# A change to a kernel

A Trainium2 kernel in raw Bass. Each change is traced through the code before it is run; then its result is given, and at the end why.

## The inputs

From the reference program:

~~~python
D_MODEL = 1024
BATCH = 1
SEQ = 256
DEPTH = 2
CTX_LEN = 256
GRID_W = 64
N_MIXERS = 2
N_LAYERS_A = (DEPTH + 1) // 2
N_LAYERS_B = DEPTH // 2
BRANCH_WIDTH = D_MODEL
DA_HEAD_DIM = 64
DA_HEADS = BRANCH_WIDTH // (2 * DA_HEAD_DIM)
DA_QK_WIDTH = DA_HEADS * 2 * DA_HEAD_DIM
DA_IN_WIDTH = 2 * DA_QK_WIDTH + 2 * BRANCH_WIDTH
GQ_HEAD_DIM = 128
GQ_HEADS = BRANCH_WIDTH // GQ_HEAD_DIM
GQ_KV_HEADS = 2
GQ_Q_WIDTH = GQ_HEADS * GQ_HEAD_DIM
GQ_KV_WIDTH = GQ_KV_HEADS * GQ_HEAD_DIM
GQ_IN_WIDTH = GQ_Q_WIDTH + 2 * GQ_KV_WIDTH + BRANCH_WIDTH
ROPE_THETA = 10000.0
Q_BLOCK = 128
NORM_EPS = 1e-6
DEPTH_2 = 1
CHUNK = 64
HEAD_DIM = 64
MIX_WIDTH = D_MODEL
A_WIDTH = MIX_WIDTH // 2
B_WIDTH = MIX_WIDTH - A_WIDTH
A_HEADS = A_WIDTH // HEAD_DIM
B_HEADS = B_WIDTH // HEAD_DIM
KV_LATENT = 128
IDX_HEADS = 4
IDX_DIM = 32
TOPK_MAX = 256
NUM_BUCKETS = 32
MAX_DISTANCE = 128
ROPE_BASE = 10000.0
RMS_EPS = 1e-6
GN_EPS = 1e-5
IN_WIDTH = sum(IN_SIZES)
_drawn_inputs = setup_inputs
def setup_inputs(seed=0):
    out = dict(first_inputs(seed))
    for name, value in second_inputs(seed + 1).items():
        if name != "x":
            out[name + "_2"] = value
    return out
def setup_inputs(seed=0):
    import zlib
    import numpy as np
    out = dict(_drawn_inputs(seed))
    spreads = {}
    factors = {'b_qk_g': 3.729,
     'q_norm_w_2': 8.0,
     'k_norm_w_2': 8.0,
     'kv_norm_w_2': 8.0,
     'rel_bias_2': 14.674,
     'ret_gn_w_2': 103.063,
     'ret_gn_b_2': 93.225,
     'norm2_w_2': 13.773}
    for name, (base, spread) in spreads.items():
        noise = np.random.default_rng([zlib.crc32(name.encode()), seed]).standard_normal(out[name].shape)
        drawn = base * np.exp(spread * noise) if base else spread * noise
        out[name] = __import__('jax').numpy.asarray(drawn.astype(out[name].dtype))
    for name, factor in factors.items():
        out[name] = (out[name] * factor).astype(out[name].dtype)
    return out
~~~

## The kernel

This version passes the check below. Parts that the changes do not touch are left out, as marked.

~~~python
import math
from contextlib import ExitStack
import concourse.bass as bass
from concourse import mybir
F32 = mybir.dt.float32
F32R = mybir.dt.float32r
ALU = mybir.AluOpType
ACTF = mybir.ActivationFunctionType
AX_X = mybir.AxisListType.X
P = 128
D = 1024
KT = D // P
XT = 2
NT = 4
COLS = 512
HALF_KT = 4
RING = 3
RAW = 6
HEADS = 8
# ... lines 20 to 29 left out
C_SILU, C_PRE, C_ADAB, C_KV, C_SUB, N_COLS = 0, 16, 32, 80, 81, 82
FIRST, SECOND = range(HALF_KT), range(HALF_KT, KT)
class Sequence:
    def __init__(self, moved):
        self.moved, self.count, self.last = moved, {}, None
    def note(self, ins, sem):
        self.count[sem.name] = self.count.get(sem.name, 0) + 1
        self.last = (sem, self.count[sem.name])
    def freed(self, ins, name):
        self.last = self.moved(name)
# ... lines 40 to 48 left out
def loads_plan():
    def both(stage, c):
        return [(stage, c, h) for h in range(2)]
    plan = []
    for c in range(8):
        plan += both("in0", c)
        for t in range(NT):
            if (c, t) in BESIDE_IN0:
# ... lines 57 to 62 stand in the diff
            if stage == "in1" and c < 2:
                plan += both("ada1", 4 + c)
    for j in range(FFN_STEPS):
        plan += [("gu", j, 0), ("gu", j, 1)]
        if j > 0:
            plan.append(("down", j - 1, 0))
    plan.append(("down", FFN_STEPS - 1, 0))
    return plan
GEMM_CHUNKS = {"ada0": 4, "in0": 8, "ada0g": 2, "ada1": 6, "out0": 2, "in1": 5, "out1": 2, "in2": 6, "out2": 2}
def sparse_keys(t):
    return (t + 1) * P
def gemm_tiles(stage, chunk):
    if stage.startswith("ada"):
        return [0]
    if stage == "out0":
# ... lines 78 to 83 left out
STEPS0 = [(n // HEADS + XT * light, n % HEADS) for n in range(XT * HEADS) for light in range(2)]
TILES0 = [0, 2, 1, 3]
FEATURE_TILES = {"turn_o0": TILES0, "turn_o1": [0, 1], "turn_o2": [0, 1], "norm2": [0, 1], "norm3": [0, 1]}
BY_TILE = [(0, 0), (1, 0), (0, 1), (1, 1)]
# ... lines 88 to 93 stand in the diff
RESTS_BESIDE1 = {5: 0, 6: 1, 7: 0, 9: 1, 10: 0, 13: 1, 15: 0}
GATED_BESIDE1 = {4: (3, 0), 8: (3, 1), 11: (4, 0), 15: (4, 1)}
def banks_plan():
    order = {b: [] for b in range(8)}
    place = {}
    def put(name, bank):
        place[name] = (bank, len(order[bank]))
        order[bank].append(name)
# ... lines 102 to 109 left out
    def norm(stage, ks=range(KT)):
        for k in ks:
            put((stage, k), 2 + k % 4)
    def to_feature(stage, tiles):
        for n, t in enumerate(tiles):
# ... lines 115 to 162 left out
    for pair in range(HALF_KT):
# ... lines 164 to 221 left out
    for j in range(FFN_STEPS):
        for t in range(XT):
            put(("gu", j, t), 4 + (t if j > 1 else j))
            put(("turn_h", j, t), 6 + t)
    return place
# ... lines 227 to 233 stand in the diff
    with ctx:
        def sb(name, shape, dt=F32):
            return ctx.enter_context(nc.sbuf_tensor(name, shape, dt))
        def sem(name):
            return ctx.enter_context(nc.semaphore(name))
        with ExitStack() as parts:
            rest_k = parts.enter_context(nc.sbuf_tensor("rest_k", [P, HEADS, NT * P], F32R))
            act_hi = parts.enter_context(nc.sbuf_tensor("act_hi", [P, KT, NT * P], F32R))
            act_lo = parts.enter_context(nc.sbuf_tensor("act_lo", [P, KT, NT * P], F32R))
            w_lo = parts.enter_context(nc.sbuf_tensor("w_lo", [P, RAW, 2048], F32R))
            parts.enter_context(nc.sbuf_tensor("w_hi_place", [P, RING, 2048], F32R))
            round_q = parts.enter_context(nc.sbuf_tensor("round_q", [P, HEADS, NT * P], F32R))
            round_k = parts.enter_context(nc.sbuf_tensor("round_k", [P, HEADS, NT * P], F32R))
            round_v = parts.enter_context(nc.sbuf_tensor("round_v", [P, NT, D], F32R))
            rest_q = parts.enter_context(nc.sbuf_tensor("rest_q", [P, NT * HEADS, P], F32R))
# ... lines 249 to 251 left out
        raw = sb("raw", [P, RAW, 2048])
        w_hi = sb("w_hi", [P, RING, 2048], F32R)
        qT = sb("qT", [P, HEADS, NT * P])
        kT = sb("kT", [P, HEADS, NT * P])
        vbuf = sb("vbuf", [P, NT, D])
        zbuf = sb("zbuf", [P, NT, D])
# ... lines 258 to 320 left out
        psum = ctx.enter_context(nc.psum_tensor("psum", [P, 8, COLS], F32))
        toep_dram = nc.dram_tensor("toep_scratch", (HEADS, COLS), F32, kind="Internal").ap()
        landed = [sem(f"raw_landed{i}") for i in range(RAW)]
# ... lines 324 to 326 left out
        full = [sem(f"bank{b}_full") for b in range(8)]
# ... lines 328 to 354 left out
        s_qc, s_qx, s_again = sem("context_features_rounded"), sem("x_features_rounded"), sem("x_and_ctx_again")
        s_rot0, s_rest0 = sem("x_features_rotated"), sem("x_features_rest")
        s_idle, s_blockhi, s_blocklo = sem("idle_operands_ready"), sem("first_blocks_rounded"), sem("first_blocks_rest")
        s_hi0, s_f0, s_lo0 = sem("first_hi_ready"), sem("first_features_copied"), sem("first_lo_ready")
# ... lines 359 to 364 stand in the diff
            return gate0[:, s, c * COLS:(c + 1) * COLS]
        def mod_rows(l, c):
            if l == 0:
# ... lines 368 to 375 left out
        ss_post = {("out0", t): 12 + 2 * t for t in range(NT)}
        ss_post.update({("out1", t): 20 + 2 * t for t in range(XT)})
        ss_lat, ss_ka = 24, 26
        def half_src(stage, c, h):
            rows = slice(h * HALF_KT * P, (h + 1) * HALF_KT * P)
            def cut(w, lo, n):
                return w[rows, lo:lo + n].rearrange("(k p) n -> p k n", p=P)
            if stage == "ada0g":
# ... lines 384 to 390 left out
            if stage in ("out0", "out1"):
# ... lines 392 to 401 left out
        def half_size(key):
            stage, c, _ = key
            return HALF_KT * IN2[c][1] if stage == "in2" else 2048
        def half_width(key):
            stage, c, _ = key
            return IN2[c][1] if stage == "in2" else D if stage == "down" else COLS
        def as_blocks(g, buf, at):
            key = halves[g]
# ... lines 410 to 422 left out
        def split_parts(g):
            key = halves[g]
            at, size = load_no[key] % RAW, half_size(key)
            if key not in ASIDE:
                return [(w_hi[:, slots[g], 0:size], raw[:, at, 0:size], w_lo[:, at, 0:size])]
            parts = []
            for i, buf in enumerate((act_hi, act_lo)):
                r = slice(i * 1024, (i + 1) * 1024)
                parts.append((buf[:, HALF_KT:KT, XT * P:], raw[:, at, r].rearrange("p (k n) -> p k n", k=HALF_KT),
                              w_lo[:, at, r].rearrange("p (k n) -> p k n", k=HALF_KT)))
            return parts
        def raw_view(n):
            return raw[:, n % RAW, 0:half_size(loads[n])].rearrange("p (k n) -> p k n", n=half_width(loads[n]))
        ada0_bufs = [buf.rearrange("p (q k n) -> p q k n", q=2, k=HALF_KT)[:, q]
                     for buf in (act_hi_f32[:], kT[:].rearrange("p h n -> p (h n)"),
                                 vbuf[:].rearrange("p t n -> p (t n)"), qT[:].rearrange("p h n -> p (h n)"))
# ... lines 439 to 441 left out
        for g, (stage, c, h) in enumerate(halves):
# ... lines 443 to 445 left out
            elif h == 0:
                firsts += 1
                released[g] = (s_wused, firsts)
            else:
                key = (stage, c, 1) if stage == "gu" else (stage, c, gemm_tiles(stage, c)[-1])
                b, n = place[key]
                released[g] = (full[b], n + 1)
        slots, slot_free, last_in, in_ring = [], [], {}, 0
        for g, key in enumerate(halves):
            slots.append(RING if key in ASIDE else in_ring % RING)
            in_ring += key not in ASIDE
            last = last_in.get(slots[g])
            b, n = place[("in1", 2, NT - 1)]
            slot_free.append(released[last] if last is not None else (full[b], n + 1) if key in ASIDE else None)
            last_in[slots[g]] = g
        landed_at, n_landed = {}, [0] * RAW
        for n, (stage, c, h) in enumerate(loads):
            n_landed[n % RAW] += 32 if stage == "gu" else 16
# ... lines 464 to 470 stand in the diff
            elif h == 0:
                firsts += 1
                emptied[n] = (s_adaused, firsts)
            else:
                b, at = place[(stage, c, 0)]
                emptied[n] = (full[b], at + 1)
# ... lines 477 to 479 left out
        for key, width in ([(("norm0", t), 1) for t in range(NT)]
# ... lines 481 to 488 left out
            pow_at[key] = (len(pows), n, width)
            pows.append((n, width))
            n += width
# ... lines 492 to 497 stand in the diff
            def load(dst, src, s):
                sp.dma_start(dst, src).then_inc(s, 16)
            def stream(n):
                if n >= RAW:
                    sp.wait_ge(*emptied[n - RAW])
                dst = raw_view(n)
                parts = half_src(*loads[n])
                if len(parts) == 1:
                    sp.dma_start(dst, parts[0]).then_inc(landed[n % RAW], 16)
                else:
                    for i, part in enumerate(parts):
                        sp.dma_start(dst[:, :, i * FFN_COLS:(i + 1) * FFN_COLS], part).then_inc(landed[n % RAW], 16)
            def modulation(c):
                for h in range(2):
# ... lines 512 to 517 stand in the diff
            modulation(0)
            stream(0)
            for t in range(XT):
                load(xs[:, XT + t, :], a["ctx"][0, t * P:(t + 1) * P, :], s_ctxin)
# ... lines 522 to 525 left out
            for n in range(2, RAW):
                stream(n)
            for n in range(RAW, len(loads)):
                if loads[n] == ("ada1", 1, 0):
                    b, at = place[("ada0", 1, 0)]
                    sp.wait_ge(full[b], at + 1)
                    for h in range(2):
                        load(gate_place[h], half_src("ada0g", 0, h)[0], s_gatein)
                if loads[n] == ("out0", 1, 0):
                    b, at = place[("s0", NT * HEADS - 1, 1)]
                    sp.wait_ge(full[b], at + 1)
                    for t in range(NT):
                        src = a["x"] if t < XT else a["ctx"]
                        load(xs[:, t, :], src[0, (t % XT) * P:(t % XT + 1) * P, :], s_again)
                    load(k_flat[:, 0:D], a["ada_b"][0, 2 * D:3 * D].partition_broadcast(P), s_par1)
# ... lines 541 to 543 left out
                if loads[n] == ("out1", 0, 0):
                    sp.wait_ge(s_res, NT)
                    load(gain2, a["norm1_w_2"][0].partition_broadcast(P), s_gain2)
                if loads[n] == ("gu", 0, 0):
                    b, at = place[("ret_s", HEADS - 1)]
                    sp.wait_ge(full[b], at + 1)
                    load(gain3, a["norm2_w_2"][0].partition_broadcast(P), s_gain3)
                if loads[n] == ("in2", 0, 0):
                    b, at = place[("pv1", XT * HEADS - 1)]
                    sp.wait_ge(full[b], at + 1)
                    load(onehot, a["k_onehot"], s_onehot)
                if loads[n] == ("in2", 3, 0):
                    b, at = place[("bias",)]
                    sp.wait_ge(free[b], at + 1)
                    sp.dma_start(toep_dram, toep).then_inc(s_toepw, 16)
                if loads[n] == ("in2", 5, 0):
                    sp.wait_ge(s_xn, xn_base["norm2"] + XT)
                    load(decay, a["k_decay"], s_par2)
                    sp.wait_ge(s_toepw, 16)
                    load(gn_wb[:, 0, :], a["ret_gn_w_2"][0].partition_broadcast(P), s_par2)
                    load(gn_wb[:, 1, :], a["ret_gn_b_2"][0].partition_broadcast(P), s_par2)
# ... lines 565 to 570 stand in the diff
                    r = slice(c * COLS, (c + 1) * COLS)
                    sp.wait_ge(s_outr, 2 * t + c + 1)
                    sp.dma_start(out[0, t * P:(t + 1) * P, r], xs[:, t, r]).then_inc(s_store, 16)
            sp.wait_ge(s_store, 32 * XT)
        def bank_full(name):
            return full[place[name][0]]
        def bank_free(name):
            return free[place[name][0]]
        def finished(name):
            b, n = place[name]
            return full[b], n + 1
# ... lines 582 to 584 left out
        def tile_cols(t, n=1):
            return slice(t * P, (t + n) * P)
        def features1(stage, k):
            return sc[:, 4 + k % 4, 0:XT * P] if stage == "norm1" else v_flat[:, 2048 + XT * P * (k % 4):2048 + XT * P * (k % 4 + 1)]
# ... lines 589 to 599 stand in the diff
            n = 2 * (2 * c + s)
            return [round_q[:, n + i, :] for i in range(2)]
        def query_rstd(p):
# ... lines 603 to 605 left out
        def queries1(h, t):
            return [round_q[:, h, tile_cols(XT * rest + t)] for rest in range(2)]
        def keys1(h, cols1):
            return [round_k[:, h, cols1], round_v[:, h, COLS + cols1.start:COLS + cols1.stop]]
        def turned1(c, t):
            if c < 2:
                return [b for b in queries1(slice(4 * c, 4 * c + 4), t)] + [float(P) ** -0.5]
            return keys1(slice(0, 2), tile_cols(t)) + [1.0]
# ... lines 614 to 621 left out
        for stage, count in (("turn_o0", 8), ("norm1", 8), ("norm1c", 8), ("turn_o1", 4), ("norm2", 4),
                             ("turn_o2", 4), ("norm3", 4), ("hidden", 2 * FFN_STEPS)):
# ... lines 624 to 626 left out
        act_of = {"in0": "norm0", "out0": "turn_o0", "in1": "norm1", "out1": "turn_o1", "in2": "norm2",
# ... lines 628 to 644 left out
        def _(pe):
            def begin(name):
                b, n = place[name]
                if n:
                    pe.wait_ge(free[b], n)
                return psum[:, b, :]
            def act_ready(stage, c, t, k):
                src = act_of[stage]
# ... lines 653 to 659 left out
                elif src in act_base:
                    if t == 0:
                        pe.wait_ge(s_act, act_base[src] + k + 1)
                elif k % HALF_KT == 0:
                    pe.wait_ge(*moved((src, t, k // HALF_KT)))
            def gemm_unit(stage, c, t, ks=range(KT)):
# ... lines 666 to 669 left out
                for k in ks:
# ... lines 671 to 675 left out
                    hi, lo = hi_block(g0 + h, kk), lo_block(g0 + h, kk)
                    if stage == "in0" and c in BY_FEATURES:
# ... lines 678 to 682 left out
                        elif k == KT - 1:
                            mm.then_inc(bank_full(name), 1)
# ... lines 685 to 691 left out
                    if k == HALF_KT - 1 and t == (gemm_tiles(stage, c)[-1] if stage != "gu" else XT - 1):
# ... lines 693 to 713 left out
            def mod_columns(l, c):
                rows = mod_rows(l, c)
# ... lines 716 to 722 left out
            def gate_row(l, s, c):
# ... lines 724 to 731 left out
                hi, lo = gate_parts(s, c)
                pe.matmul(o, ones[:], hi, start=True, stop=False)
                pe.matmul(o, ones[:], lo, start=False, stop=True).then_inc(bank_full(name), 1)
            def norm(stage, ks=range(KT)):
# ... lines 736 to 740 left out
                if stage == "norm1c":
                    for k in ks:
# ... lines 743 to 746 left out
                        if k % 2:
                            mm.then_inc(bank_full(name), 1)
                    return
                for k in ks:
# ... lines 751 to 753 left out
                    mm.then_inc(bank_full((stage, k)), 1)
            def norm_tile(stage, t):
                pe.wait_ge(s_xn, xn_base[stage] + t + 1)
                for h in range(2):
# ... lines 758 to 761 left out
                    mm.then_inc(bank_full((stage, t, h)), 1)
            def to_feature(stage, tiles, src, parts=(0, 1)):
                for t in tiles:
                    pe.wait_ge(s_tok, tok_base[stage] + feature_no(stage, t) + 1)
                    for h in parts:
# ... lines 767 to 771 left out
                        mm.then_inc(bank_full((stage, t, h)), 1)
            def turn(name, blocks=4):
# ... lines 774 to 777 left out
                mm.then_inc(bank_full(name), 1)
            def turn_probs(name, src, blocks):
# ... lines 780 to 782 left out
                mm.then_inc(bank_full(name), 1)
# ... lines 784 to 791 left out
            pe.transpose(o[:, 0:16], vecs[0:16, :], ident[0:16, 0:16]).then_inc(bank_full(("silu",)), 1)
            stay_awake(1, 6)
            pe.wait_ge(s_cst, 1)
            def norm0_part(n, s):
# ... lines 796 to 801 left out
                mm.then_inc(bank_full(name), 1)
# ... lines 803 to 807 left out
            pe.transpose(o[:, 0:N_COLS], vecs[0:N_COLS, :], ident[0:N_COLS, 0:N_COLS]).then_inc(bank_full(("cols",)), 1)
# ... lines 809 to 832 left out
                        gemm_unit("in0", 0, t, ks=range(2 * n, 2 * n + 2))
            for t in range(XT):
                gemm_unit("in0", 0, t, ks=range(6, KT))
            def scores0(p):
# ... lines 837 to 851 stand in the diff
                    gemm_unit("in0", c, t, ks=range(KT) if c else range(6, KT))
                if (c, t) in BESIDE_IN0:
                    for h in range(2):
# ... lines 855 to 857 left out
                if (c, t) == (5, 2):
                    pe.wait_ge(s_rest0, len(units0))
                    scores0(0)
                    scores0(1)
            def values0(p):
                t, h = STEPS0[p]
                blocks = NT if t < XT else XT
                pe.wait_ge(*moved(("t0", p)))
                o = begin(("pv0", p))
# ... lines 867 to 870 left out
                mm.then_inc(bank_full(("pv0", p)), 1)
            for p in range(NT * HEADS):
                pe.wait_ge(s_comb, p + 1)
                turn_probs(("t0", p), sc[:, 4 + p % 2, :], XT if STEPS0[p][0] >= XT else NT)
# ... lines 875 to 921 left out
            def scores1(p):
# ... lines 923 to 928 left out
                pe.matmul(o, q_lo, k_hi, start=False, stop=True).then_inc(bank_full(("s1", p)), 1)
            def values1(p):
# ... lines 931 to 937 left out
                mm.then_inc(bank_full(("pv1", p)), 1)
# ... lines 939 to 978 left out
            def index_dots(t):
                for i in range(4):
                    rows = slice(32 * i, 32 * i + 32)
# ... lines 982 to 1031 left out
            def scores2(t, *steps):
# ... lines 1033 to 1035 left out
                for p, e in o:
                    rows = slice(64 * e, 64 * e + 64)
# ... lines 1038 to 1116 left out
            def down(j, tiles=range(XT)):
# ... lines 1118 to 1120 left out
                for t in tiles:
                    pe.wait_ge(*moved(("turn_h", j, t)))
                    for c in range(2):
                        w = slice(c * COLS, (c + 1) * COLS)
                        o = down_out[(t, c)]
                        for i in range(2):
                            k = 2 * (j % 2) + i
                            x_hi, x_lo = act_hi[:, k, tile_cols(XT + t)], act_lo[:, k, tile_cols(XT + t)]
                            hi, lo = hi_columns(g, i, c), lo_block(g, i)[:, w]
# ... lines 1130 to 1153 left out
        def _(act):
            seq = Sequence(moved)
            done_halves = [0]
            def split_through(g):
                while done_halves[0] <= min(g, len(halves) - 1):
                    n = done_halves[0]
                    at, size = load_no[halves[n]], half_size(halves[n])
# ... lines 1161 to 1163 left out
                    for hi, weights, _ in split_parts(n):
                        ins = act.activation(hi, weights, ACTF.Copy)
# ... lines 1166 to 1176 left out
            def square_sum(name, src, dst_junk, accum=None):
                act.wait_ge(*seq.last)
                if accum is None:
                    ins = act.activation(dst_junk, src, ACTF.Square)
                else:
                    ins = act.activation(dst_junk, src, ACTF.Square, accum_out=accum)
                assert seq.count.get(s_sq.name, 0) == sq_no[name], name
                seq.note(ins.then_inc(s_sq, 1), s_sq)
            def first_hi(n, s):
# ... lines 1186 to 1188 left out
                tokens = tile_cols(XT * s, XT)
                for i, k in enumerate((2 * n, 2 * n + 1)):
                    ps = psum[:, place[name][0], tile_cols(XT * i, XT)]
                    scale, bias = mod[:, 0, 0, k, s:s + 1], mod[:, 0, 1, k, s:s + 1]
                    seq.note(act.activation(act_hi[:, k, tokens], ps, ACTF.Identity, scale=scale, bias=bias).then_inc(s_hi0, 1), s_hi0)
# ... lines 1194 to 1198 left out
            def round_block(h, kk):
                g, at = h, load_no[halves[h]]
                act.wait_ge(landed[at % RAW], landed_at[at])
                hi, weights = (part[:, kk * COLS:(kk + 1) * COLS] for part in split_parts(g)[0][0:2])
                done = s_whi if kk == HALF_KT - 1 else s_blockhi
                seq.note(act.activation(hi, weights, ACTF.Copy).then_inc(done, 1), done)
                if kk == HALF_KT - 1:
                    done_halves[0] += 1
            def to_feature(stage, tiles, parts=(0, 1)):
                for t in tiles:
                    act.wait_ge(*finished(features_used(stage, t)))
                    for h in parts:
                        act.wait_ge(*finished((stage, t, h)))
                        ps = psum[:, place[(stage, t, h)][0], :].rearrange("p (k n) -> p k n", k=HALF_KT)
                        dst = act_hi[:, h * HALF_KT:(h + 1) * HALF_KT, tile_cols(t)]
                        if stage == "turn_o0":
                            ins = act.activation(dst, ps, ACTF.Identity, scale=cols[:, C_SUB:C_SUB + 1], bias=zero[:])
                        else:
                            ins = act.activation(dst, ps, ACTF.Copy)
                        seq.note(ins.then_inc(s_h, 1), s_h)
            def move(dst, name, n=COLS, scale=1.0, wait_for=None):
# ... lines 1220 to 1222 left out
                src = psum[0:dst.shape[0], place[name][0], 0:n]
                if len(dst.shape) == 3:
                    src = src.rearrange("p (k n) -> p k n", k=dst.shape[1])
                seq.freed(act.activation(dst, src, ACTF.Copy, scale=scale).then_inc(bank_free(name), 1), name)
            def tanh_half(dst, name, n=COLS):
                act.wait_ge(*finished(name))
                seq.note(act.activation(dst, psum[:, place[name][0], 0:n], ACTF.Tanh, scale=0.5).then_inc(s_tanh, 1), s_tanh)
            def load(dst, src, s):
                act.dma_start(dst, src).then_inc(s, 16)
# ... lines 1232 to 1236 left out
            seq.note(act.activation(silu_t[:, 1, :], silu_t[:, 0, :], ACTF.Tanh, scale=0.5).then_inc(s_silu, 1), s_silu)
# ... lines 1238 to 1265 left out
            round_block(1, 3)
            move(mod_rows(0, 3), ("ada0", 3, 0))
            first_hi(3, 0)
# ... lines 1269 to 1284 stand in the diff
                    act.wait_ge(s_summed, 2)
                if 1 <= n <= len(units0):
                    round_x(n - 1)
                if 0 <= n < len(units0):
# ... lines 1289 to 1295 left out
            def exp0(p):
                t = STEPS0[p][0]
# ... lines 1298 to 1301 left out
                for s in range(2):
                    b = place[("s0", p, s)][0]
                    seq.freed(act.activation(sc[:, 2 * (p % 2) + s, 0:n], psum[:, b, 0:n], ACTF.Exp,
                                                 bias=nmax[:, p % 2, s:s + 1], accum_out=rsum[:, p % 2, s:s + 1]).then_inc(bank_free(("s0", p, s)), 1), ("s0", p, s))
            def out0(p):
                t, h = STEPS0[p]
# ... lines 1308 to 1331 left out
            seq.note(act.activation(lam_s[:, 2:4], lam_s[:, 0:2], ACTF.Exp).then_inc(s_lamout, 1), s_lamout)
# ... lines 1333 to 1348 left out
            def out_unit(stage, c, t):
# ... lines 1350 to 1352 left out
                if c == 0:
                    seq.note(act.activation(y_tok[:, t, 0:COLS], ps, ACTF.Copy).then_inc(s_a, 1), s_a)
                act.wait_ge(*seq.last)
                n0 = ss_post[(stage, t)]
                ins = act.activation(zbuf[:, NT - 1, 0:COLS] if c else sc[:, 7, :], ps, ACTF.Square, accum_out=ss[:, n0 + c:n0 + c + 1])
                if c == 0:
                    seq.freed(ins.then_inc(bank_free(name), 1), name)
                else:
                    seq.note(ins.then_inc(s_psq, 1), s_psq)
# ... lines 1362 to 1365 left out
            def norm_square(stage, t, at):
                act.wait_ge(s_res, at + 1)
# ... lines 1368 to 1373 left out
            def modulated1(stage, k):
# ... lines 1375 to 1381 left out
                scale, bias = mod[:, 1, 0, k, s:s + 1], mod[:, 1, 1, k, s:s + 1]
# ... lines 1383 to 1388 left out
                ins = act.activation(features1(stage, k), ps, ACTF.Identity, scale=scale, bias=bias)
# ... lines 1390 to 1410 left out
            def move_turned1(name):
                _, c, t = name
                hi, _, scale = turned1(c, t)
# ... lines 1414 to 1451 left out
            def round_piece(i):
# ... lines 1453 to 1459 left out
                ins = act.activation(hi, weights, ACTF.Copy)
# ... lines 1461 to 1633 left out
        def _(pool):
# ... lines 1635 to 1660 left out
        def _(dve):
            seq = Sequence(moved)
            done_halves = [0]
            def split_through(g):
                while done_halves[0] <= min(g, len(halves) - 1):
                    n = done_halves[0]
                    dve.wait_ge(s_whi, n + 1)
                    for hi, weights, rest in split_parts(n):
                        ins = dve.tensor_tensor(rest, weights, hi.bitcast(F32), ALU.subtract)
# ... lines 1670 to 1680 left out
            def split_piece(i):
                n = done_halves[0]
                parts = split_parts(n)
# ... lines 1684 to 1689 left out
                ins = dve.tensor_tensor(rest, weights, hi.bitcast(F32), ALU.subtract)
# ... lines 1691 to 1716 left out
            def to_feature(stage, tiles, parts=(0, 1)):
                for t in tiles:
                    dve.wait_ge(*finished(features_used(stage, t)))
                    for h in parts:
# ... lines 1721 to 1724 left out
                        lo, hi = act_lo[:, r, tile_cols(t)], act_hi[:, r, tile_cols(t)].bitcast(F32)
                        if stage == "turn_o0":
                            ins = dve.scalar_tensor_tensor(out=lo, in0=ps, scalar=cols[:, C_SUB:C_SUB + 1], in1=hi,
                                                           op0=ALU.mult, op1=ALU.subtract)
                        else:
                            ins = dve.tensor_tensor(lo, ps, hi, ALU.subtract)
                        seq.freed(ins.then_inc(bank_free(name), 1), name)
            def rope(src, table, heads, half, dst, src_name=None, on_done=None):
# ... lines 1733 to 1745 left out
                ins = dve.tensor_tensor(tb[:, :, 1, :], x[:, :, 0, :], sins[1], ALU.mult)
# ... lines 1747 to 1775 left out
            seq.freed(dve.tensor_copy(cols[:, 16:N_COLS], psum[:, place[("cols",)][0], 16:N_COLS]).then_inc(bank_free(("cols",)), 1), ("cols",))
# ... lines 1777 to 1779 left out
            def mod_sums(l, c):
# ... lines 1781 to 1787 left out
                seq.freed(dve.tensor_tensor(mod[:, l, 1 - w, r], ps, b, ALU.add).then_inc(bank_free(nm), 1), nm)
# ... lines 1789 to 1794 left out
            def first_sums(n):
# ... lines 1796 to 1799 left out
                for w in range(2):
                    b0 = C_ADAB + KT * w + 2 * n
                    b = cols[:, b0:b0 + 2].unsqueeze(2).broadcast_to((P, 2, 2))
                    ins = dve.tensor_tensor(mod[:, 0, 1 - w, r], ps[:, 2 * w:2 * w + 2], b, ALU.add)
                    if w:
                        seq.freed(ins.then_inc(bank_free(nm), 1), nm)
                    else:
                        seq.note(ins.then_inc(s_v, 1), s_v)
# ... lines 1808 to 1811 left out
            def first_lo(n, s):
                name = ("norm0", s, n)
                tokens = tile_cols(XT * s, XT)
                dve.wait_ge(*seq.last)
                for i, k in enumerate((2 * n, 2 * n + 1)):
                    if i:
                        dve.wait_ge(s_hi0, feature0_no(s, k) + 1)
                        seq.freed(dve.tensor_scalar(sc[:, 4 + k % 4, tokens], psum[:, place[name][0], tile_cols(XT * i, XT)],
                                                    mod[:, 0, 0, k, s:s + 1], mod[:, 0, 1, k, s:s + 1], ALU.mult, ALU.add)
                                  .then_inc(bank_free(name), 1), name)
# ... lines 1822 to 1824 left out
                    seq.note(dve.tensor_tensor(act_lo[:, k, tokens], sc[:, 4 + k % 4, tokens], act_hi[:, k, tokens].bitcast(F32),
                                               ALU.subtract).then_inc(s_lo0, 1), s_lo0)
            def split_block(h, kk):
# ... lines 1828 to 1834 left out
                seq.note(dve.tensor_tensor(rest, weights, hi.bitcast(F32), ALU.subtract).then_inc(done, 1), done)
# ... lines 1836 to 1854 left out
            split_block(1, 3)
            first_sums(3)
            first_lo(3, 0)
            first_lo(3, 1)
# ... lines 1859 to 1869 stand in the diff
                x = psum[:, place[name][0], 0:XT * P]
                ta, tb = sc[:, 3, 0:XT * P], sc[:, 4, 0:XT * P]
                dve.wait_ge(*seq.last)
                seq.note(dve.tensor_tensor(ta, x, rope_cos, ALU.mult).then_inc(s_v, 1), s_v)
# ... lines 1874 to 1887 stand in the diff
                    rotate0(n)
                if 1 <= n <= len(units0):
                    rest_x(n - 1)
                if (c, t) in COLUMNS_IN0:
                    mod_sums(1, COLUMNS_IN0[(c, t)])
            def gate_block(c, s, k):
                h, kk = divmod(k, HALF_KT)
                if kk == 0 and not s:
                    if c:
                        n = load_no[("ada0g", c, h)]
                        dve.wait_ge(landed[n % RAW], landed_at[n])
                    elif not h:
                        dve.wait_ge(s_gatein, 32)
                w = raw_view(load_no[("ada0g", c, h)])[:, kk, :] if c else gate_place[h][:, kk, :]
                value, total = cols[:, 8 * s + k:8 * s + k + 1], gate_sum(s, c)
                dve.wait_ge(*seq.last)
                if k:
                    ins = dve.scalar_tensor_tensor(out=total, in0=w, scalar=value, in1=total, op0=ALU.mult, op1=ALU.add)
                else:
                    ins = dve.tensor_scalar(total, w, value, None, ALU.mult)
                done = s_summed if k == KT - 1 else s_v
                seq.note(ins.then_inc(done, 1), done)
            def unit_in0(c, t):
# ... lines 1911 to 1913 left out
                for chunk, k in SUMMED_IN0.get((c, t), ()):
# ... lines 1915 to 1932 left out
            seq.note(dve.tensor_scalar(neg_lambda, lam_s[:, 3:4], LAMBDA_INIT, lam_s[:, 2:3], ALU.subtract,
                                        ALU.subtract).then_inc(s_v, 1), s_v)
            def max0(p):
                n = XT * P if STEPS0[p][0] >= XT else NT * P
                dve.wait_ge(*finished(("s0", p, 0)))
                dve.wait_ge(*finished(("s0", p, 1)))
                b = place[("s0", p, 0)][0]
                seq.note(dve.tensor_reduce(nmax[:, p % 2, :], psum[:, b:b + 2, 0:n], AX_X, ALU.max, negate=True).then_inc(s_mx, 1), s_mx)
            def comb0(p):
                n = XT * P if STEPS0[p][0] >= XT else NT * P
                dve.wait_ge(*moved(("s0", p, 0)))
                dve.wait_ge(*moved(("s0", p, 1)))
# ... lines 1945 to 1956 left out
            def gate_z(dst, name):
                dve.wait_ge(s_tanh, n_tanh[0] + 1)
                n_tanh[0] += 1
                seq.freed(dve.scalar_tensor_tensor(out=dst, in0=dst, scalar=1.0, in1=psum[:, place[name][0], :],
                                                       op0=ALU.add, op1=ALU.mult).then_inc(bank_free(name), 1), name)
            n_tanh = [0]
            def sub_mean(t):
                dve.wait_ge(s_hsq, STEPS0.index((t, HEADS - 1)) + 1)
                n0 = 32 + 8 * t
                mean_power(("sub", t), ss[:, n0:n0 + 8], 8, 1.0 / P)
            def gated(t, heads=range(HEADS)):
                dve.wait_ge(*moved(("pv0", STEPS0.index((t, HEADS - 1)))))
# ... lines 1969 to 2012 left out
            for c in range(2):
                for s in range(2):
                    hi, lo = gate_parts(s, c)
# ... lines 2016 to 2110 left out
            def turned_rest1(n):
                name = ("turn1", *units1[n])
                c, t = units1[n]
                hi, lo, scale = turned1(c, t)
# ... lines 2115 to 2519 left out
    rows, cols = tok // 64, tok % 64
# ... lines 2521 to 2525 left out
    half = 32
# ... lines 2527 to 2549 left out
def kernel(**inputs):
# ... lines 2551 to 2559 left out
    for key, v in arrays.items():
        args[key[3:]] = nc.dram_tensor(key, v.shape, mybir.dt.from_np(v.dtype), kind="ExternalInput").ap()
# ... lines 2562 to 2565 left out
~~~

## The check

Each version is built for the chip and then run in the instruction-level simulator with its race detector on. The run must end, and the outputs must be finite and agree with the reference within bounds. A version can fail by a data race, a semaphore race, a deadlock, NaN or inf, wrong values, a read of memory that it has not written, or a refusal by the build. The simulator fills memory that was never written with NaN and refuses most reads of bytes that still belong to an earlier tile.

## Change 1, to the kernel above

~~~diff
--- before.py
+++ after.py
@@ -57,6 +57,8 @@
                 plan += both(*BESIDE_IN0[(c, t)])
         if c == 4:
             plan += both("ada0g", 1)
+        elif c == 6:
+            plan.append(("doubled", 0, 0))
     for stage, chunks in (("out0", 2), ("in1", 5), ("out1", 2), ("in2", 6), ("out2", 2)):
         for c in range(chunks):
             plan += both(stage, c)
@@ -88,6 +90,7 @@
 ASIDE = {("out1", 1, 1), ("in2", 1, 1), ("in2", 3, 1), ("out2", 0, 0), ("gu", 0, 0), ("down", 0, 0)}
 BESIDE_ATTENTION0 = {p: (6 + p // 16, (p // 4) % NT, [range(0, 1), range(1, 4), range(4, 5), range(5, 8)][p % 4])
                      for p in range(NT * HEADS)}
+DOUBLED_BEFORE = {("out0", 0, 0): range(2, 4), ("out0", 0, 1): range(4, 9), ("out0", 1, 0): range(9, 10), ("out0", 1, 1): range(10, 16)}
 SPLITS_BESIDE0 = [4, 14, 18, 30]
 RESTS_BESIDE0 = {5: 0, 7: 1, 15: 0, 17: 1, 19: 0, 27: 1}
 ROUND_BESIDE1 = {1: 0, 2: 1, 4: 0, 5: 1, 8: 0, 9: 1}
@@ -227,7 +230,7 @@
 def block_kernel(nc, a, out):
     loads = loads_plan()
     load_no = {key: n for n, key in enumerate(loads)}
-    halves = [key for key in loads if not key[0].startswith("ada")]
+    halves = [key for key in loads if not key[0].startswith("ada") and key[0] != "doubled"]
     half_no = {key: g for g, key in enumerate(halves)}
     place = banks_plan()
     ctx = ExitStack()
@@ -359,6 +362,7 @@
         s_res, s_yret = sem("residual_ready"), sem("retention_head_done")
         s_sumused, s_summed, s_sumsplit = sem("summed_half_used"), sem("gate_sum_ready"), sem("gate_sum_split")
         s_gatein = sem("first_gate_chunk_in")
+        s_doubled = [sem(f"doubled_queries{i}") for i in range(2)]
         N_CIN, N_VEC, N_LATE = 3, 4, 9
         mrow1g = gate0[:, 0, :]
         def gate_sum(s, c):
@@ -464,7 +468,10 @@
             landed_at[n] = n_landed[n % RAW]
         emptied, firsts = {}, 0
         for n, (stage, c, h) in enumerate(loads):
-            if stage == "ada0g":
+            if stage == "doubled":
+                b, at = place[("s0", NT * HEADS - 1, 1)]
+                emptied[n] = (full[b], at + 1)
+            elif stage == "ada0g":
                 emptied[n] = (s_sumused, h + 1)
             elif not stage.startswith("ada"):
                 emptied[n] = released[half_no[(stage, c, h)]]
@@ -492,6 +499,9 @@
         assert n <= 128
         def bank(name, n=COLS):
             return psum[:, place[name][0], 0:n]
+        LOW, HIGH = slice(0, 64), slice(64, P)
+        doubled_at = load_no[("doubled", 0, 0)] % RAW
+        doubled = [buf[:, doubled_at, :].rearrange("p (s r i n) -> p s r i n", s=2, r=4, i=2) for buf in (raw, w_lo)]
         block = ctx.enter_context(nc.Block())
         @block.sync
         def _(sp):
@@ -512,6 +522,20 @@
                     n = 2 * c + h
                     for w, src in enumerate(half_src("ada0", c, h)):
                         sp.dma_start(ada0_bufs[n][:, :, w * 2 * P:(w + 1) * 2 * P], src).then_inc(ada0_landed[n], 16)
+            def doubled_queries(pair):
+                t, h = STEPS0[2 * pair]
+                if pair == 0:
+                    sp.wait_ge(s_rest0, HEADS)
+                elif pair >= 2:
+                    b, at = place[("s0", 2 * pair - 3, 1)]
+                    sp.wait_ge(full[b], at + 1)
+                r = slice(2 * (pair % 2), 2 * (pair % 2) + 2)
+                tokens = qT[:, h, :].rearrange("p (s t n) -> p s t n", s=2, t=XT)[:, :, t, :]
+                rests = zbuf[:].rearrange("p a (b n) -> p (a b) n", n=P)[:, 2 * pair:2 * pair + 2, :]
+                for s, own in enumerate((LOW, HIGH)):
+                    for half in (LOW, HIGH):
+                        sp.dma_start(doubled[0][half, s, r, 0, :], tokens[own]).then_inc(s_doubled[pair % 2], 16)
+                        sp.dma_start(doubled[0][half, s, r, 1, :], rests[own]).then_inc(s_doubled[pair % 2], 16)
             load(silu_t[0:8, 0, :], a["c"].rearrange("a (k p) -> (a k) p", p=P), s_cin)
             load(silu_t[8:16, 0, :], a["c_ctx"].rearrange("(k p) -> k p", p=P), s_cin)
             load(ident[:], a["k_ident"], s_cin)
@@ -565,6 +589,13 @@
                     for t in range(XT):
                         band = bass.AP(toep_dram.tensor, t * P, [[1, P], [COLS, HEADS], [1, 256]])
                         load(biasm[:, t], band, s_toepr)
+                if loads[n][0] == "doubled":
+                    sp.wait_ge(*emptied[n - RAW])
+                    for pair in range(2):
+                        doubled_queries(pair)
+                    continue
+                for pair in DOUBLED_BEFORE.get(loads[n], ()):
+                    doubled_queries(pair)
                 stream(n)
             for t in range(XT):
                 for c in range(2):
@@ -589,11 +620,14 @@
         units0 = [(c, t) for c in BY_FEATURES for t in range(NT)]
         rest_steps = rest_q[:].rearrange("p (t h s) n -> p t h s n", t=XT, h=HEADS)
         rope_cos, rope_sin = sc[:, 0, 0:XT * P], sc[:, 0, XT * P:]
+        def by_tile(features):
+            return features.rearrange("p (t n) -> p t n", t=XT)
         def features0(n, s):
             h, tokens = n % HEADS, tile_cols(XT * s, XT)
             if n < HEADS:
-                return round_q[:, h, tokens].rearrange("p (t n) -> p t n", t=XT), rest_steps[:, :, h, s, :], 0.125
-            return [buf[:, h, tokens].rearrange("p (t n) -> p t n", t=XT) for buf in (round_k, rest_k)] + [1.0]
+                return [(slice(0, P), by_tile(round_q[:, h, tokens]), rest_steps[:, :, h, s, :])], 0.125
+            return [(own, by_tile(buf[own, h, tokens]), by_tile(buf[other, h, tokens]))
+                    for buf, own, other in ((round_k, LOW, HIGH), (rest_k, HIGH, LOW))], 1.0
         def rotated0(n):
             return sc[:, 1, XT * P * (n % 2):XT * P * (n % 2 + 1)]
         def gate_parts(s, c):
@@ -837,15 +871,13 @@
                 t, h = STEPS0[p]
                 keys = slice(0, NT * P) if t < XT else slice(XT * P, NT * P)
                 n = keys.stop - keys.start
-                o = [begin(("s0", p, s)) for s in range(2)]
-                for i in range(3):
-                    for s in range(2):
-                        rows = slice(64 * s, 64 * s + 64)
-                        q = rest_q[rows, p, :] if i == 2 else round_q[rows, h, tile_cols(t)]
-                        k = (rest_k if i == 1 else round_k)[rows, h, keys]
-                        mm = pe.matmul(o[s][:, 0:n], q, k, start=(i == 0), stop=(i == 2))
-                        if i == 2:
-                            mm.then_inc(bank_full(("s0", p, s)), 1)
+                pe.wait_ge(s_doubled[p // 2 % 2], 128 * (p // 4 + 1))
+                for s in range(2):
+                    o = begin(("s0", p, s))
+                    k = (round_k, rest_k)[s][:, h, keys]
+                    for i in range(2):
+                        mm = pe.matmul(o[:, 0:n], doubled[1][:, s, p % 4, i, :], k, start=(i == 0), stop=(i == 1))
+                    mm.then_inc(bank_full(("s0", p, s)), 1)
             units = [(c, t) for c in range(6) for t in range(NT)]
             for n, (c, t) in enumerate(units):
                 if n >= XT:
@@ -1269,16 +1301,18 @@
             first_hi(3, 1)
             split_through(2)
             def round_x(n):
-                dst, _, scale = features0(n, 0)
+                parts, scale = features0(n, 0)
                 act.wait_ge(s_rot0, n + 1)
-                src = rotated0(n).rearrange("p (t n) -> p t n", t=XT)
-                seq.note(act.activation(dst, src, ACTF.Copy, scale=scale).then_inc(s_qx, 1), s_qx)
+                for own, dst, _ in parts:
+                    ins = act.activation(dst, by_tile(rotated0(n)[own]), ACTF.Copy, scale=scale)
+                seq.note(ins.then_inc(s_qx, 1), s_qx)
             def round_context(n):
-                dst, _, scale = features0(n, 1)
+                parts, scale = features0(n, 1)
                 name = ("in0", *units0[n])
                 act.wait_ge(*finished(name))
-                src = psum[:, place[name][0], XT * P:].rearrange("p (t n) -> p t n", t=XT)
-                seq.note(act.activation(dst, src, ACTF.Copy, scale=scale).then_inc(s_qc, 1), s_qc)
+                for own, dst, _ in parts:
+                    ins = act.activation(dst, by_tile(psum[own, place[name][0], XT * P:]), ACTF.Copy, scale=scale)
+                seq.note(ins.then_inc(s_qc, 1), s_qc)
             def unit0(c, t):
                 n = (c - BY_FEATURES[0]) * NT + t
                 if n == HEADS:
@@ -1859,11 +1893,12 @@
             split_through(2)
             dve.wait_ge(s_par, 16)
             def rest_x(n):
-                hi, lo, scale = features0(n, 0)
+                parts, scale = features0(n, 0)
                 dve.wait_ge(s_qx, n + 1)
-                src = rotated0(n).rearrange("p (t n) -> p t n", t=XT)
-                seq.note(dve.scalar_tensor_tensor(out=lo, in0=src, scalar=scale, in1=hi.bitcast(F32), op0=ALU.mult,
-                                                  op1=ALU.subtract).then_inc(s_rest0, 1), s_rest0)
+                for own, hi, lo in parts:
+                    ins = dve.scalar_tensor_tensor(out=lo, in0=by_tile(rotated0(n)[own]), scalar=scale, in1=hi.bitcast(F32),
+                                                   op0=ALU.mult, op1=ALU.subtract)
+                seq.note(ins.then_inc(s_rest0, 1), s_rest0)
             def rotate0(n):
                 name = ("in0", *units0[n])
                 dve.wait_ge(s_qc, n + 1)
@@ -1874,14 +1909,15 @@
                 for q in range(4):
                     to, at = slice(32 * q, 32 * q + 32), slice(32 * (q ^ 1), 32 * (q ^ 1) + 32)
                     seq.note(dve.tensor_tensor(tb[to], x[at], rope_sin[at], ALU.mult).then_inc(s_v, 1), s_v)
-                hi, lo, scale = features0(n, 1)
-                context = psum[:, place[name][0], XT * P:].rearrange("p (t n) -> p t n", t=XT)
+                parts, scale = features0(n, 1)
                 dve.wait_ge(*seq.last)
                 if n >= 2:
                     dve.wait_ge(s_qx, n - 1)
                 seq.note(dve.tensor_tensor(rotated0(n), ta, tb, ALU.add).then_inc(s_rot0, 1), s_rot0)
-                seq.freed(dve.scalar_tensor_tensor(out=lo, in0=context, scalar=scale, in1=hi.bitcast(F32), op0=ALU.mult,
-                                                   op1=ALU.subtract).then_inc(bank_free(name), 1), name)
+                for own, hi, lo in parts:
+                    ins = dve.scalar_tensor_tensor(out=lo, in0=by_tile(psum[own, place[name][0], XT * P:]), scalar=scale,
+                                                   in1=hi.bitcast(F32), op0=ALU.mult, op1=ALU.subtract)
+                seq.freed(ins.then_inc(bank_free(name), 1), name)
             def unit0(c, t):
                 n = (c - BY_FEATURES[0]) * NT + t
                 if 0 <= n < len(units0):
~~~

### Trace

1. The hunks, in order.
 - `loads_plan`: one entry `("doubled", 0, 0)` after chunk 6 of `in0`.
 - `DOUBLED_BEFORE`: pairs 2-3 before `out0,0,0`, 4-8 before `out0,0,1`, 9 before `out0,1,0`, 10-15 before `out0,1,1`.
 - `halves` leaves the new entry out.
 - Two semaphores `s_doubled`.
 - `emptied` of the new entry: full of `("s0", 31, 1)`.
 - Views `doubled` over one slot of `raw` and `w_lo`.
 - SP function `doubled_queries`, from `qT` and `zbuf` into `raw`.
 - SP loop: the new entry and the `DOUBLED_BEFORE` calls, placed just before `stream(n)`.
 - `features0`: keys now packed as high and rest halves in `round_k` and `rest_k`.
 - `scores0`: two 128-row matmuls per half in place of three 64-row ones.
 - `round_x`, `round_context`, `rest_x`, `rotate0`: loops over parts, with the increment on the last instruction.

2. Key packing. For `round_k`, own is LOW and other is HIGH: rows 0-63 hold the rounded first half, rows 64-127 its rest. For `rest_k`, rows 64-127 hold the rounded second half, rows 0-63 its rest. `scores0` multiplies `(round_k, rest_k)[s]` by queries duplicated on both row halves, i=0 rounded and i=1 rest. The sum is hi·hi + hi·lo + lo·hi + lo·lo, the old three products plus a tiny one. The values agree.

3. Operands of the rest instructions. `in0` and `hi` both start at `own`, so two SBUF inputs share a quadrant. The output starts 64 partitions away; the passing `rotate0` already writes `tb[to]` from `x[at]` at a shifted start. PSUM is only one input in `rotate0`. Legal.

4. Are the aliases real? The `parts` tensors are allocated and released, then `raw`, `w_hi`, `qT`, `kT`, `vbuf`, `zbuf` follow with the same sizes as `w_lo`, `w_hi_place`, `round_q`, `round_k`, `round_v`, `rest_q`. Lines 249-251 are left out, but the order and sizes (48, 24, 16, 16, 16, 16 KiB) indicate that `raw` lies on `w_lo`, `qT` on `round_q`, and `zbuf` on `rest_q`. Writing `doubled[0]` and reading `doubled[1]` then reach the same bytes.

5. Indices. `STEPS0[2*pair]` is (pair//8, pair%8), and steps 2·pair and 2·pair+1 are tiles t and t+2. `tokens` picks `[:, :, t, :]`, which are those two tiles. `rest_q` is indexed (t h s), so step p is block p, matching `2 * pair:2 * pair + 2`. Destination r is 2·(pair%2) plus 0 or 1, equal to p%4. One slot holds 2·4·2·128 = 2048 elements. Every shape is [64, 2, 128]. Correct.

6. Counts on `s_doubled`. Each pair issues 2·2·2 = 8 DMAs of 16, hence 128. Steps 0-1 need 128 on semaphore 0; steps 2-3 need 128 on semaphore 1; step 4 (pair 2) needs 256 on semaphore 0; step 31 (pair 15) needs 128·8 = 1024 on semaphore 1. Pair 2 waits for `("s0", 1, 1)`, the last reader of pair 0's slots, and that score itself needed the full 128. So two pairs never fill one count together. This closes both the overwrite and the semaphore-race questions.

7. Source readiness. Pair 0 waits for `s_rest0` ≥ 8. `rest_x(7)` comes after `rotate0(7)` on DVE, and both waited for ACT's roundings through `s_qc` and `s_qx`. The queries of all eight heads are complete.

8. Do the remaining pairs get issued in time? SP runs one stream in order. The loads after the new entry N include `in0` chunk 7 and then `out0,0,0`, `out0,0,1`, `out0,1,0`, `out0,1,1`. Before `out0,0,1`, pairs 4-8 go out: pair 8 waits for step 13, which needs only pair 6. After this, pairs 0-8 are issued, serving steps 0-17.

9. Next, SP reaches `loads[n] == ("out0", 1, 0)`. The unchanged block comes first: `b, at = place[("s0", NT * HEADS - 1, 1)]` then `sp.wait_ge(full[b], at + 1)`. NT·HEADS−1 is 31, so SP waits for the scores of step 31. The `for pair in DOUBLED_BEFORE.get(loads[n], ())` loop stands below this block, just before `stream(n)`. So pair 9 has not been issued here, nor have pairs 10-15, which belong to the next load.

10. PE side. `scores0(18)` executes `pe.wait_ge(s_doubled[9 % 2], 128 * 5)`, which is 640 on semaphore 1. Pairs 1, 3, 5, 7 have given 512. Only pair 9 can bring 640, and it sits behind SP's wait. PE issues in order, so it never reaches step 31. Could `full[b]` get to at+1 otherwise? `put` numbers a bank's contents in order and each fill adds one; step 31's fill is the one that makes at+1. There is no other source. SP and PE wait on each other for ever.

11. A second place: the `landed` counts. The loop `for n, (stage, c, h) in enumerate(loads)` runs `n_landed[n % RAW] += 32 if stage == "gu" else 16` for the new entry as well, yet its branch ends in `continue` and its DMAs increment only `s_doubled`. From then on every `landed_at` in that slot is 16 too high. The next half there, `out0,1,1` if nothing stands between, would wait for a count that only the slot's following load could supply, and that load waits for this half to be emptied. This is a further hang, met later than step 10.

12. The rest of the slot. `stream` for N+6 waits `emptied[N]`, the scores of step 31, and pairs 10-15 stand before it, so that wait alone would be sound. ACT and DVE instructions whose increments ride on the last part complete in order on a strict FIFO queue, and nothing there changes the finding.

13. Weighing. Packing, indices, semaphore totals and slot reuse hold. The SP wait on step 31 ahead of pair 9 is a cycle on every schedule, and it comes before the `landed` excess can matter. The forecast is a deadlock during the first attention, with PE stopped at step 18.

Verdict before the run: it deadlocks (chance of passing: 3 in 100).

### Result

The version read memory that it had not written, or went out of bounds.

~~~text
RuntimeError: Attempt to read data for sbuf tensor qT (id: 20) accessed memory that's potentially conflicting with
  - round_q (line 248, 
~~~

## Trying a fix

The message, cut after "line 248,", refuses a read through `qT` (id 20) of bytes that `round_q` owns; 248 is listed with `round_q`. `round_x` and `round_context` write the queries through `round_q`, then `doubled_queries` has SP read them through `qT`, as the change's `tokens` line says. Step 4 took shared addresses as permission. The same slip stands in `rests` (`zbuf` for `rest_q`) and in filling `raw` but reading `w_lo`. Each access needs the owning tensor's name, with a float32 view so that SP's DMA does not cast. Behind it wait steps 9 to 11: pairs 9 to 15 must precede SP's wait for step 31, so moving only the loop above it is insufficient while pairs 10 to 15 belong to the next load; and `landed` must not count the entry.

~~~diff
--- before.py
+++ after.py
@@ -91,5 +91,5 @@
 BESIDE_ATTENTION0 = {p: (6 + p // 16, (p // 4) % NT, [range(0, 1), range(1, 4), range(4, 5), range(5, 8)][p % 4])
                      for p in range(NT * HEADS)}
-DOUBLED_BEFORE = {("out0", 0, 0): range(2, 4), ("out0", 0, 1): range(4, 9), ("out0", 1, 0): range(9, 10), ("out0", 1, 1): range(10, 16)}
+DOUBLED_BEFORE = {("out0", 0, 0): range(2, 4), ("out0", 0, 1): range(4, 9), ("out0", 1, 0): range(9, 16)}
 SPLITS_BESIDE0 = [4, 14, 18, 30]
 RESTS_BESIDE0 = {5: 0, 7: 1, 15: 0, 17: 1, 19: 0, 27: 1}
@@ -465,5 +465,5 @@
         landed_at, n_landed = {}, [0] * RAW
         for n, (stage, c, h) in enumerate(loads):
-            n_landed[n % RAW] += 32 if stage == "gu" else 16
+            n_landed[n % RAW] += 32 if stage == "gu" else 0 if stage == "doubled" else 16
             landed_at[n] = n_landed[n % RAW]
         emptied, firsts = {}, 0
@@ -502,5 +502,5 @@
         LOW, HIGH = slice(0, 64), slice(64, P)
         doubled_at = load_no[("doubled", 0, 0)] % RAW
-        doubled = [buf[:, doubled_at, :].rearrange("p (s r i n) -> p s r i n", s=2, r=4, i=2) for buf in (raw, w_lo)]
+        doubled = w_lo[:, doubled_at, :].rearrange("p (s r i n) -> p s r i n", s=2, r=4, i=2)
         block = ctx.enter_context(nc.Block())
         @block.sync
@@ -531,10 +531,10 @@
                     sp.wait_ge(full[b], at + 1)
                 r = slice(2 * (pair % 2), 2 * (pair % 2) + 2)
-                tokens = qT[:, h, :].rearrange("p (s t n) -> p s t n", s=2, t=XT)[:, :, t, :]
-                rests = zbuf[:].rearrange("p a (b n) -> p (a b) n", n=P)[:, 2 * pair:2 * pair + 2, :]
+                tokens = round_q[:, h, :].bitcast(F32).rearrange("p (s t n) -> p s t n", s=2, t=XT)[:, :, t, :]
+                rests = rest_q[:, 2 * pair:2 * pair + 2, :].bitcast(F32)
                 for s, own in enumerate((LOW, HIGH)):
                     for half in (LOW, HIGH):
-                        sp.dma_start(doubled[0][half, s, r, 0, :], tokens[own]).then_inc(s_doubled[pair % 2], 16)
-                        sp.dma_start(doubled[0][half, s, r, 1, :], rests[own]).then_inc(s_doubled[pair % 2], 16)
+                        sp.dma_start(doubled[half, s, r, 0, :].bitcast(F32), tokens[own]).then_inc(s_doubled[pair % 2], 16)
+                        sp.dma_start(doubled[half, s, r, 1, :].bitcast(F32), rests[own]).then_inc(s_doubled[pair % 2], 16)
             load(silu_t[0:8, 0, :], a["c"].rearrange("a (k p) -> (a k) p", p=P), s_cin)
             load(silu_t[8:16, 0, :], a["c_ctx"].rearrange("(k p) -> k p", p=P), s_cin)
@@ -551,4 +551,6 @@
                 stream(n)
             for n in range(RAW, len(loads)):
+                for pair in DOUBLED_BEFORE.get(loads[n], ()):
+                    doubled_queries(pair)
                 if loads[n] == ("ada1", 1, 0):
                     b, at = place[("ada0", 1, 0)]
@@ -595,6 +597,4 @@
                         doubled_queries(pair)
                     continue
-                for pair in DOUBLED_BEFORE.get(loads[n], ()):
-                    doubled_queries(pair)
                 stream(n)
             for t in range(XT):
@@ -877,5 +877,5 @@
                     k = (round_k, rest_k)[s][:, h, keys]
                     for i in range(2):
-                        mm = pe.matmul(o[:, 0:n], doubled[1][:, s, p % 4, i, :], k, start=(i == 0), stop=(i == 1))
+                        mm = pe.matmul(o[:, 0:n], doubled[:, s, p % 4, i, :], k, start=(i == 0), stop=(i == 1))
                     mm.then_inc(bank_full(("s0", p, s)), 1)
             units = [(c, t) for c in range(6) for t in range(NT)]
~~~

Every read now names the tensor that wrote the bytes. All sixteen pairs are issued before SP waits for step 31, pair 15 waiting only for step 27, and `landed` counts only loads that raise it. The main risk is the build: a float32 DMA into the float32r tensor `w_lo`, which matmuls read as float32r, may be refused as unrounded although its source bytes are rounded. Left-out waits around `round_q` weigh less. Chance of passing: 54 in 100.

The patched version passed the check.

The run confirms that owner-named reads, the pairs ahead of the step 31 wait and the corrected `landed` count pass together; no hunk was run alone, and the patched version was not run on a chip. For the refused read the patch changes only the name: if the paired tensors start at the same addresses, which step 4 infers past the left-out lines 249 to 251, the same bytes move and that part only quiets the check. The reordering removes the wait cycle of steps 9 and 10. No part of the change is given up: `out0,1,0` already waited for step 31. The feared build refusal did not come.

## Why change 1 failed

The deciding rule is the stated check: most reads of bytes that still belong to an earlier tile are refused, this DMA's among them, even where a wait orders the read after the writes. Before the change `scores0` read `round_q` and `rest_q` under their own names, and DVE read `raw` and wrote `w_lo`. If `qT` starts where `round_q` does, a chip would see the right data for the refused access, since `s_rest0` orders it after the writes.

The trace in hindsight. Step 4 met the place and closed it wrongly: "Writing `doubled[0]` and reading `doubled[1]` then reach the same bytes." Same bytes was taken as sufficient. Step 7 holds, but it shows only that the queries are complete in time, not that `qT` may read them.

Steps 9 and 10 hold on recount: pairs 1, 3, 5 and 7 give 4 × 128 = 512, step 18 needs 640, and pair 9 stands behind the wait on step 31. But step 13 ranked this first, while pair 0's read must happen before step 0, eighteen steps earlier.

Step 11's excess also holds by the printed count. The failing run stopped before either hang could show. The patched version removes the causes of both: it issues `range(9, 16)` ahead of the wait and adds 0 to `n_landed` for `doubled`.

To carry over. When a change reads existing on-chip data through a second tensor that shares its address, check that the name read is the name that wrote the bytes, for DMA sources as well as operands. Then rank faults by which instruction executes first.
